# A change to a kernel

A Trainium2 kernel in raw Bass. Each change is traced through the code before it is run; then its result is given, and at the end why.

## The inputs

From the reference program:

~~~python
D_MODEL = 1024
BATCH = 1
SEQ = 2048
DEPTH = 1
DEC_BATCH = 8
DEC_SEQ = 16
PAST_LEN = 4096
CHUNK = 64
POOL_WINDOWS = (2, 4, 8, 16)
POOL_PAST = max(POOL_WINDOWS) - 1
POOL_WIDTH = D_MODEL // 4
POOL_GROUP = POOL_WIDTH // len(POOL_WINDOWS)
CONV_WIDTH = 3 * D_MODEL // 8
CONV_K = 31
SCONV_WIDTH = D_MODEL - POOL_WIDTH - CONV_WIDTH
SCONV_K = 3
MIX_WIDTH = POOL_WIDTH + CONV_WIDTH + SCONV_WIDTH
IN_WIDTH = POOL_WIDTH + 2 * CONV_WIDTH + 3 * SCONV_WIDTH
D_FF = -(-8 * D_MODEL // (3 * 256)) * 256
EPS = 1e-6
kernel_name = 'hybrid_pool_conv_streaming_step'
_drawn_inputs = setup_inputs
def setup_inputs(seed: int = 0) -> dict:
    key = jax.random.key(seed)
    ks = jax.random.split(key, 25)
    f32 = jnp.float32
    def nrm(k, shape, s):
        return jax.random.normal(k, shape, f32) * s
    D = D_MODEL
    return {
        'x_prompt': nrm(ks[0], (BATCH, SEQ, D), 1.0),
        'x_sample': nrm(ks[1], (DEC_BATCH, DEC_SEQ, D), 1.0),
        'c_prompt': nrm(ks[2], (BATCH, D), 1.0),
        'c_sample': nrm(ks[3], (DEC_BATCH, D), 1.0),
        'state_pool': nrm(ks[4], (DEPTH, DEC_BATCH, POOL_PAST, POOL_WIDTH), 1.0),
        'state_conv': nrm(ks[5], (DEPTH, DEC_BATCH, CONV_K - 1, CONV_WIDTH), 0.5),
        'state_sconv': nrm(ks[6], (DEPTH, DEC_BATCH, SCONV_K - 1, SCONV_WIDTH), 1.0),
        'w_ada': nrm(ks[7], (DEPTH, D, 6 * D), 0.5 * D ** -0.5),
        'b_ada': nrm(ks[8], (DEPTH, 6 * D), 0.02),
        'g_pre_mix': 1.0 + nrm(ks[9], (DEPTH, D), 0.05),
        'g_post_mix': 1.0 + nrm(ks[10], (DEPTH, D), 0.05),
        'g_pre_ffn': 1.0 + nrm(ks[11], (DEPTH, D), 0.05),
        'g_post_ffn': 1.0 + nrm(ks[12], (DEPTH, D), 0.05),
        'w_in': nrm(ks[13], (DEPTH, D, IN_WIDTH), D ** -0.5),
        'w_pool': nrm(ks[14], (DEPTH, len(POOL_WINDOWS), POOL_GROUP, POOL_GROUP), POOL_GROUP ** -0.5),
        's_pool': 1.0 + nrm(ks[15], (DEPTH, POOL_WIDTH), 0.05),
        'w_dw': nrm(ks[16], (DEPTH, CONV_K, CONV_WIDTH), CONV_K ** -0.5),
        'b_dw': nrm(ks[17], (DEPTH, CONV_WIDTH), 0.02),
        'ln_g': 1.0 + nrm(ks[18], (DEPTH, CONV_WIDTH), 0.05),
        'ln_b': nrm(ks[19], (DEPTH, CONV_WIDTH), 0.02),
        'w_sc': nrm(ks[20], (DEPTH, SCONV_K, SCONV_WIDTH), SCONV_K ** -0.5),
        'w_out': nrm(ks[21], (DEPTH, MIX_WIDTH, D), MIX_WIDTH ** -0.5),
        'w_gate': nrm(ks[22], (DEPTH, D, D_FF), D ** -0.5),
        'w_up': nrm(ks[23], (DEPTH, D, D_FF), D ** -0.5),
        'w_down': nrm(ks[24], (DEPTH, D_FF, D), D_FF ** -0.5),
    }
def setup_inputs(seed=0):
    import zlib
    import numpy as np
    out = dict(_drawn_inputs(seed))
    spreads = {}
    factors = {'g_post_mix': 3.474,
     'g_pre_ffn': 2.9,
     'g_post_ffn': 4.042,
     's_pool': 7.748,
     'b_dw': 8.0,
     'ln_g': 7.315,
     'ln_b': 37.401}
    for name, (base, spread) in spreads.items():
        noise = np.random.default_rng([zlib.crc32(name.encode()), seed]).standard_normal(out[name].shape)
        drawn = base * np.exp(spread * noise) if base else spread * noise
        out[name] = __import__('jax').numpy.asarray(drawn.astype(out[name].dtype))
    for name, factor in factors.items():
        out[name] = (out[name] * factor).astype(out[name].dtype)
    return out
~~~

## The kernel

This version passes the check below. Parts that the changes do not touch are left out, as marked.

~~~python
from contextlib import ExitStack
import concourse.bass as bass
from concourse import mybir
F32 = mybir.dt.float32
F32R = mybir.dt.float32r
BF16 = mybir.dt.bfloat16
ALU = mybir.AluOpType
ACT = mybir.ActivationFunctionType
P = 128
D = 1024
KD = D // P
T_SAMPLE, T_PROMPT = 128, 2048
SEQS, STEPS = 8, 16
TILES = (T_SAMPLE + T_PROMPT) // P
TB = 3
# ... lines 16 to 19 left out
N = TB * P
RUNS = NT[0] * P // STEPS
EPS = 1e-6
ALIGN, OPERAND = 64, 1024
ROWS = 1 + SEQS
C_PAD, STRIPS = 32, 4
BIAS = C_PAD * (STRIPS - 1) + ROWS
MOD_K = BIAS + 1
WINDOWS = (2, 4, 8, 16)
PAST = max(WINDOWS) - 1
NPOOL, NCONV, NSC = 2, 3, 3
TAPS, STAPS = 31, 3
HIST, SHIST = TAPS - 1, STAPS - 1
# ... lines 33 to 35 left out
NF = FF // P
ORDER = [("a", 0), ("g", 0), ("a", 1), ("g", 1), ("a", 2), ("g", 2), ("h", 0), ("c", 0), ("b", 0),
         ("h", 1), ("c", 1), ("b", 1), ("h", 2), ("c", 2), ("b", 2), ("x", 0), ("x", 1)]
NIN = len(ORDER)
# ... lines 40 to 43 left out
HIGH = {("h", 0): ("c", 0), ("h", 1): ("c", 1), ("h", 2): ("c", 2),
        ("a", 0): ("b", 1), ("a", 1): ("b", 2), ("a", 2): ("b", 0)}
NY1 = NPOOL + NSC
# ... lines 47 to 59 stand in the diff
        STREAM += [("in", c_ + 1, j_) for j_ in range(0 if c_ else EARLY, NIN)]
    if c_:
        STREAM += [("dn", c_ - 1, k_) for k_ in range(NF)]
    STREAM += [("gu", c_, m_, i_) for m_ in range(NF) for i_ in range(2)]
STREAM += [("dn", NB - 1, k_) for k_ in range(NF)]
TOTAL = len(STREAM)
UNIT = {key: n for n, key in enumerate(STREAM)}
SPLITS = []
for key_ in STREAM:
    SPLITS.append((SPLITS[-1] if SPLITS else 0) + (key_[0] != "ada"))
NORMS = [("M", 0), ("M", 1), ("F", 0)]
RES = [("mix", 0)]
for c_ in range(1, NB):
    if c_ + 1 < NB:
        NORMS.append(("M", c_ + 1))
    NORMS.append(("F", c_))
    RES += [("mix", c_), ("ffn", c_ - 1)]
# ... lines 77 to 88 stand in the diff
E_FOLD = E_CNT + NPOOL * PAST
E_END = E_FOLD + ROWS + 1
Q_G1, Q_G2, Q_SP, Q_WDW, Q_BDW, Q_LG, Q_LB, Q_WSC = 0, 8, 16, 18, 18 + 93, 114, 117, 120
# ... lines 92 to 94 left out
        self.sem, self.n = sem, 0
# ... lines 96 to 116 left out
def evac_count(b, j):
    return NIN * b + j + 1
def ff_count(b, m):
    return NF * b + m + 1
def stage(b, i):
    return 4 * b + i + 1
def build(nc, x_all, c_all, consts, consts_a, cols, gpost, b_ada, w_ada, w_mix, w_pool, w_gu, w_dn,
          st_pool, st_conv, st_sconv, y_all, o_pool_p, o_conv_p, o_sconv_p,
          o_pool_s, o_conv_s, o_sconv_s, x1_all):
    ctx = ExitStack()
    with ctx:
        def sb(name, shape, dt=F32, scope=ctx, align=ALIGN):
            return scope.enter_context(nc.sbuf_tensor(name, shape, dt, align_bytes=align))
# ... lines 130 to 135 stand in the diff
            raw = sb("raw", [P, RING, D], scope=under, align=OPERAND)
        wlo = sb("wlo", [P, RING, D], F32R, align=OPERAND)
        with ExitStack() as under:
            pr = sb("pr", [P, 15, N], scope=under, align=OPERAND)
        y_pr = sb("y_pr", [P, 15, N], F32R, align=OPERAND)
        with ExitStack() as under:
            wsum = sb("wsum", [P, 2, WSUM], scope=under, align=OPERAND)
        y_ws = sb("y_ws", [P, 2, WSUM], F32R, align=OPERAND)
        con = sb("con", [P, C_END])
        con_a = sb("con_a", [P, E_END])
        col = sb("col", [P, Q_END])
        shsc = sb("shsc", [P, 4, KD, ROWS])
        gate1 = sb("gate1", [P, D])
        gate2 = sb("gate2", [P, D])
# ... lines 150 to 163 left out
        with ExitStack() as under:
            mod = sb("mod", [MOD_K, 3, D], scope=under)
            xa_s = sb("xa_s", [P, NPOOL, SEQS, PAST + STEPS], scope=under)
            u_s = sb("u_s", [P, NCONV, RUNS, HIST + STEPS], scope=under)
            su_s = sb("su_s", [P, NSC, RUNS, SHIST + STEPS], scope=under)
# ... lines 169 to 173 left out
        g_hi = sb("g_hi", [P, G_RING, N], F32R, align=OPERAND)
        g_lo = sb("g_lo", [P, G_RING, N], F32R, align=OPERAND)
        ps = ctx.enter_context(nc.psum_tensor("ps", [P, 8, 512], F32))
        ident = con[:, C_ID:C_ID + P]
        eps = con[:, C_EPS:C_EPS + 1]
        ones = con_a[:, E_ONES:E_ONES + P]
        c_landed = sem("c_landed")
        const_landed = sem("const_landed")
        gpost_landed = sem("gpost_landed")
# ... lines 183 to 188 stand in the diff
        stored = sem("stored")
        states_stored = sem("states_stored")
        pad_zeroed = sem("pad_zeroed")
# ... lines 192 to 194 left out
        ada_read = sem("ada_read")
        cols_full = sem("cols_full")
        mod_ready = sem("mod_ready")
        gates_full = sem("gates_full")
        gates_made = sem("gates_made")
        w_hi = sem("w_hi")
        w_lo = sem("w_lo")
        w_used = sem("w_used")
# ... lines 203 to 210 left out
        evac_done = sem("evac_done")
# ... lines 212 to 214 left out
        stage_full = sem("stage_full")
        stage_read = sem("stage_read")
# ... lines 217 to 236 left out
        pool_step = sem("pool_step")
        x_v = x_all.rearrange("(n p) d -> p n d", p=P)
        x1_v = x1_all.rearrange("(n p) d -> p n d", p=P)
# ... lines 240 to 245 stand in the diff
            return pr[:, SLOT[kind] + j, :]
        def y_low(i):
            kind, j = Y[i]
# ... lines 249 to 256 left out
        def bank_pair(bank):
            return ps[:, bank:bank + 2, :].rearrange("p a n -> p (a n)")
# ... lines 259 to 262 left out
        def _(sp):
            def source(n):
                key = STREAM[n]
                if key[0] == "ada":
                    return w_ada[key[1]]
                if key[0] == "in":
                    return w_mix[key[2]]
                if key[0] == "out":
                    return w_mix[NIN + key[2]]
                if key[0] == "gu":
                    return w_gu[2 * key[2] + key[3]]
                return w_dn[key[2]]
            def load(*key):
# ... lines 276 to 281 stand in the diff
                    sp.dma_start(xt[:, t, :], x_v[:, T0[b] + t, :]).then_inc(x_landed, 16)
            def load_res(src, b):
                for t in range(NT[b]):
                    sp.dma_start(xr[:, t, :], src[:, T0[b] + t, :]).then_inc(res_landed, 16)
            def store(dst, kind, b):
                sp.wait_ge(res_tiles, res_all(RES.index((kind, b))))
                sp.dma_start(dst[:, T0[b]:T0[b] + NT[b], :], xr[:, 0:NT[b], :]).then_inc(stored, 16)
# ... lines 289 to 330 stand in the diff
                sp.wait_ge(pooled_ready, NPOOL * (b + 1))
                sp.wait_ge(yc_ready, NSC * (b + 1))
                n = NT[b] * P
                for src, dst in (((xa[:, :, n:n + PAST], o_pool_p), (u[:, :, n:n + HIST], o_conv_p),
                                  (su[:, :, n:n + SHIST], o_sconv_p)) if last else
                                 ((xa_s[:, :, :, :], o_pool_s), (u_s[:, :, 0:SEQS, :], o_conv_s),
                                  (su_s[:, :, 0:SEQS, :], o_sconv_s))):
                    sp.dma_start(dst, src).then_inc(states_stored, 16)
            for c in range(NB):
                for k in range(NMIX):
                    load("out", c, k)
                if c + 1 < NB:
                    for j in range(0 if c else EARLY, NIN):
# ... lines 344 to 348 left out
                        if j == 15 and c:
                            wait_stored("mix", c)
                            sp.wait_ge(xn_ready, norm("F", c) + 1)
                            load_res(x1_v, c - 1)
                if c:
                    for k in range(NF):
# ... lines 355 to 357 left out
                        if c == NB - 1 and k == 14:
                            wait_stored("mix", c)
                            sp.wait_ge(xn_ready, norm("F", c) + 1)
                            load_res(x1_v, c - 1)
                for m in range(NF):
                    for i in range(2):
                        load("gu", c, m, i)
                    if m == 4 and c + 2 < NB:
                        sp.wait_ge(t_full, KD * (norm("F", c) + 1))
                        if c:
                            sp.wait_ge(res_tiles, res_all(RES.index(("ffn", c - 1))))
# ... lines 369 to 371 left out
                    if m == 9:
                        if c:
                            wait_stored("ffn", c - 1)
                        else:
                            wait_stored("mix", 0)
                            sp.wait_ge(xn_ready, norm("F", 0) + 1)
# ... lines 378 to 383 left out
            for t in tile_order(r):
                sp.wait_ge(res_tiles, res_tile(r, t))
                sp.dma_start(y_v[:, T0[NB - 1] + t, :], xr[:, t, :]).then_inc(stored, 16)
            sp.wait_ge(states_stored, 16 * 6)
            sp.wait_ge(stored, 16 * (len(RES) - 1 + NT[NB - 1]))
        @block.tensor
        def _(pe):
            def mm(out, lhsT, rhs, start, stop):
                return nc.tensor.matmul(out, lhsT, rhs, start=start, stop=stop, skip_group_check=True)
            def wait_split(n):
# ... lines 394 to 417 stand in the diff
                        o = (i * KD + k) * (ROWS + 1)
# ... lines 419 to 428 stand in the diff
                    pe.wait_ge(xn_ready, q + 1)
                if k >= 2:
                    pe.wait_ge(t_read, KD * q + k - 1)
                for t in range(NT[NORMS[q][1]]):
                    last = nc.tensor.transpose(ps[:, k % 2, t * P:(t + 1) * P], xt[:, t, k * P:(k + 1) * P], ident)
                last.then_inc(t_full, 1)
            def by_columns(n, out, q, w, wait_h):
                s = n % RING
                w_h, w_l = chan(whi[:, s, :]), chan(wlo[:, s, :])
                for k in range(KD):
# ... lines 439 to 442 left out
                    last = mm(out, w_l[:, k, :], h_hi[:, k, 0:w], False, k == KD - 1)
                last.then_inc(w_used, 1)
            def project(b, j):
                n, q, w = UNIT["in", b, j], norm("M", b), NT[b] * P
                if j >= 2:
                    pe.wait_ge(evac_done, evac_count(b, j - 2))
                elif b == 1:
                    pe.wait_ge(t_read, KD * (q + 1))
                else:
                    pe.wait_ge(t_read, KD * q + KD - 1 + j)
                wait_split(n)
                by_columns(n, ps[:, j % 2, 0:w], q, w, j == 0)
            def by_rows(r, tiles, units, before=None):
                for t in tiles:
                    for n, high, low, first, end, parts, count in units:
                        s, c, bank = n % RING, slice(t * P, (t + 1) * P), sum_bank(r, t)
                        if first and before is not None:
                            before(t)
                        if t == tiles[0]:
                            pe.wait_ge(parts, count)
                            wait_split(n)
                        for st, mv, one, two in ((high, whi, first, False), (high, wlo, False, False),
                                                 (low, whi, False, end)):
                            for h in range(2):
                                w = slice(512 * h, 512 * h + 512)
                                last = mm(ps[:, bank + h, :], st[:, c], mv[:, s, w], one, two)
                        if t == tiles[-1]:
                            last.then_inc(w_used, 1)
                        elif end and r == len(RES) - 1:
# ... lines 472 to 479 stand in the diff
                    if c and t == TB - 1:
                        pe.wait_ge(silu_ready, ff_count(c - 1, NF - 1))
                        pe.wait_ge(g_ready, ff_count(c - 1, NF - 1))
                    elif c == NB - 1 and t == 0:
                        pe.wait_ge(silu_ready, ff_count(c - 1, NF - 2))
                        pe.wait_ge(g_ready, ff_count(c - 1, NF - 2))
                by_rows(r, range(NT[c]), [(n, y_high(k), y_low(k), k == 0, k == NMIX - 1, y_lo_ready, NMIX * c + k + 1)],
                        before)
            def down(b, ks):
                r, units = RES.index(("ffn", b)), []
                for k in ks:
                    at = NF * b + k
                    units.append((UNIT["dn", b, k], g_hi[:, at % G_RING, :], g_lo[:, at % G_RING, :], k == 0, k == NF - 1,
# ... lines 493 to 500 left out
            def gate_up(b, m):
                q, w = norm("F", b), NT[b] * P
                for i in range(2):
# ... lines 504 to 508 left out
                    elif i == 0:
                        pe.wait_ge(mix_read, res_tile(RES.index(("ffn", b - 1)), NT[b - 1] - 1) if b else res_all(0))
                    wait_split(n)
                    by_columns(n, ps[:, gu_bank(m, i), 0:w], q, w, m == 0 and i == 0)
            def statistics(b, i):
                w = NT[b] * P
                out = ps[:, 2 + i, 0:w]
                if i < NPOOL:
# ... lines 517 to 523 stand in the diff
                    pe.wait_ge(z_summed, b)
                    last = mm(out, ones, pslot("g", 2)[:, 0:w], True, True)
                elif b:
                    pe.wait_ge(zsq_summed, b)
                    last = mm(out, ones, pslot("b", 0)[:, 0:w], True, True)
                elif i == 2:
                    pe.wait_ge(z_ready, NCONV * (b + 1))
                    for j in range(NCONV):
                        last = mm(out, ones, pslot("a", j)[:, 0:w], j == 0, j == NCONV - 1)
                else:
                    pe.wait_ge(zsq_ready, NCONV * (b + 1))
                    for j in range(NCONV):
# ... lines 536 to 583 stand in the diff
                    if 0 < c < NB - 1:
                        for ch in CHUNKS_AFTER.get(k, []):
                            if ch == 0:
                                pe.wait_ge(silu_ready, ff_count(c - 1, NF - 2))
                                pe.wait_ge(g_ready, ff_count(c - 1, NF - 2))
                            transposes(norm("M", c + 1), ch)
# ... lines 590 to 595 stand in the diff
                        transposes(norm("F", 0), ch)
                else:
                    for k in range(NF):
                        if c < NB - 1 or k >= G_RING:
                            down(c - 1, [k])
                        elif k == 0:
                            down(c - 1, range(G_RING))
                        ch = (k - 6) // 2
                        if k >= 6 and k % 2 == 0 and ch < KD:
                            if ch == 0 and c + 1 < NB:
                                pe.wait_ge(evac_done, evac_count(c + 1, NIN - 1))
# ... lines 607 to 619 left out
        def _(act):
            own = Steps(act_step)
            def high(n):
                s = n % RING
                act.wait_ge(w_landed[s], landed(n))
                nc.scalar.activation(whi[:, s, :], raw[:, s, :], ACT.Copy).then_inc(w_hi, 1)
            def ahead(*key):
                n = UNIT[key] + LEAD
                if n < TOTAL and STREAM[n][0] != "ada":
                    high(n)
            def x_square(q, t):
                kind, b = NORMS[q]
                if kind == "M":
                    if t == 0:
                        act.wait_ge(x_landed, 16 * (loads_before_norm(q) + NT[b]))
                    src = xt[:, t, :]
                else:
                    act.wait_ge(res_tiles, res_tile(RES.index(("mix", b)), t))
                    src = xr[:, t, :]
# ... lines 639 to 643 left out
            def x_normalise(q, t):
# ... lines 645 to 649 left out
                src = xt if kind == "M" else xr
# ... lines 651 to 653 left out
            def mix_squares(kind, b):
                r = RES.index((kind, b))
                for i, t in enumerate(tile_order(r)):
                    if r == len(RES) - 1 and i < NT[b] - 1:
                        act.wait_ge(tile_done, i + 1)
                    else:
                        act.wait_ge(w_used, UNIT[("out", b, NMIX - 1) if kind == "mix" else ("dn", b, NF - 1)] + 1)
# ... lines 661 to 664 left out
            def modulate(q, k):
                kind, b = NORMS[q]
                ph, w, c0 = int(kind == "F"), NT[b] * P, P if b == 0 else 0
                if k == 0:
                    act.wait_ge(mod_ready, 2 + 2 * ph)
                act.wait_ge(t_full, KD * q + k + 1)
                if KD * q + k >= 2:
                    act.wait_ge(h_lo_ready, KD * q + k - 1)
                if b == 0:
                    act.wait_ge(sample_mod, KD * ph + k + 1)
                nc.scalar.activation(h_f[:, k % 2, c0:w], ps[:, k % 2, c0:w], ACT.Identity,
                                     scale=shsc[:, 2 * ph + 1, k, 0:1], bias=shsc[:, 2 * ph, k, 0:1])\
                    .then_inc(t_read, 1)
            def h_split(q, k):
                w = NT[NORMS[q][1]] * P
                act.wait_ge(t_read, KD * q + k + 1)
                nc.scalar.activation(h_hi[:, k, 0:w], h_f[:, k % 2, 0:w], ACT.Copy).then_inc(h_hi_ready, 1)
            def evacuate(b, j):
                kind, c = ORDER[j]
                w = NT[b] * P
                act.wait_ge(w_used, UNIT["in", b, j] + 1)
                src = ps[:, j % 2, 0:w]
                if kind != "x":
                    dst = early[:, j, :] if b == 1 and j < EARLY else pslot(kind, c)[:, 0:w]
                    i = nc.scalar.activation(dst, src, ACT.Sigmoid if kind == "g" else ACT.Copy)
                elif b == 0:
                    act.wait_ge(state_landed, 48)
                    own.step(nc.scalar.activation(
                        xa_s[:, c, :, PAST:], src[:, 0:P].rearrange("p (s t) -> p s t", s=SEQS), ACT.Copy))
                    i = nc.scalar.activation(xa[:, c, PAST:PAST + w - P], src[:, P:], ACT.Copy)
                else:
                    i = nc.scalar.activation(xa[:, c, PAST:PAST + w], src, ACT.Copy)
                i.then_inc(evac_done, 1)
            def pooled_out(b, c):
                w = NT[b] * P
                act.wait_ge(stage_full, stage(b, c))
                nc.scalar.activation(pslot("g", c)[:, 0:w], ps[:, 2 + c, 0:w], ACT.Copy,
                                     scale=col[:, Q_SP + c:Q_SP + c + 1]).then_inc(stage_read, 1)
            def mean_out(b):
                w = NT[b] * P
                act.wait_ge(stage_full, stage(b, 2))
                nc.scalar.activation(pslot("g", 2)[:, 0:w], ps[:, 4, 0:w], ACT.Copy, scale=1.0 / (NCONV * P))\
                    .then_inc(stage_read, 1)
# ... lines 708 to 712 left out
            def var_out(b):
                w = NT[b] * P
                act.wait_ge(stage_full, stage(b, 3))
                r, v = pslot("b", 0)[:, 0:w], pslot("g", 2)[:, 0:w]
                nc.scalar.activation(v, ps[:, 5, 0:w], ACT.Identity, scale=1.0 / (NCONV * P), bias=eps)\
                    .then_inc(stage_read, 1)
                act.wait_ge(stage_read, stage(b, 3))
# ... lines 720 to 722 left out
            def y_split(b, i):
                kind, c = Y[i]
                w = NT[b] * P
                if kind == "g":
                    act.wait_ge(stage_read, stage(b, c))
# ... lines 728 to 732 left out
                nc.scalar.activation(y_high(i)[:, 0:w], pslot(kind, c)[:, 0:w], ACT.Copy).then_inc(y_hi_ready, 1)
# ... lines 734 to 742 left out
            def hidden_high(b, k):
                at = NF * b + k
                act.wait_ge(g_ready, at + 1)
                if at >= G_RING:
                    b0, k0 = divmod(at - G_RING, NF)
                    act.wait_ge(w_used, UNIT["dn", b0, k0] + 1)
                w = NT[b] * P
                nc.scalar.activation(g_hi[:, at % G_RING, 0:w], g_f[:, k, 0:w], ACT.Copy).then_inc(g_hi_ready, 1)
            act.wait_ge(c_landed, 16)
# ... lines 752 to 761 stand in the diff
            for t in range(NT[0]):
# ... lines 763 to 813 stand in the diff
                    if 0 < c < NB - 1:
                        for ch in CHUNKS_AFTER.get(k, []):
                            modulate(norm("M", c + 1), ch)
                            h_split(norm("M", c + 1), ch)
                    elif c and k >= NMIX - G_RING:
                        hidden_high(c - 1, k - (NMIX - G_RING))
                if c + 1 < NB:
                    j0 = 0 if c else EARLY
                    for j in range(j0, NIN):
# ... lines 823 to 855 left out
                for m in range(NF):
# ... lines 857 to 860 left out
                    act.wait_ge(w_used, UNIT["gu", c, m, 0] + 1)
# ... lines 862 to 895 left out
        def _(pool):
            steps = Steps(pool_step)
            def rstd(ssq, out, t0, t1, done):
                w, n = slice(t0, t1), t1 - t0
                at = steps.step(nc.gpsimd.tensor_tensor(ssq[:, w], ssq[:, w], con[:, C_EPS:C_EPS + n], ALU.add))
# ... lines 901 to 941 left out
        def _(dve):
# ... lines 943 to 950 left out
            def low(n):
                s = n % RING
                dve.wait_ge(w_hi, SPLITS[n])
                tt(wlo[:, s, :], raw[:, s, :], whi[:, s, :].bitcast(F32), ALU.subtract).then_inc(w_lo, 1)
            def ahead(*key):
                n = UNIT[key] + LEAD
                if n < TOTAL and STREAM[n][0] != "ada":
                    low(n)
            def columns(i, bank):
                dve.wait_ge(cols_full, i + 1)
                src = ps[:, bank, 0:2 * KD * (ROWS + 1)].rearrange("p (n m) -> p n m", m=ROWS + 1)
                dst = shsc[:, 2 * i:2 * i + 2, :, :].rearrange("p i k r -> p (i k) r")
                after(own.step(nc.vector.tensor_copy(dst, src[:, :, 0:ROWS])))
                tt(dst, dst, src[:, :, ROWS:ROWS + 1].to_broadcast([P, 2 * KD, ROWS]), ALU.add).then_inc(mod_ready, 1)
                g0 = (Q_G1, Q_G2)[i]
                dve.wait_ge(mod_ready, (1, 3)[i])
                stt(shsc[:, 2 * i + 1, :, :], shsc[:, 2 * i + 1, :, :], 1.0,
                    col[:, g0:g0 + KD].unsqueeze(2).to_broadcast([P, KD, ROWS]), ALU.add, ALU.mult)\
                    .then_inc(mod_ready, 1)
            def gate(i, bank):
                dve.wait_ge(gates_full, i + 1)
                src = ps[:, bank:bank + 2, :].rearrange("p a n -> p (a n)")
                dst, by = ((gate1_first, gate1), (gate1, gate1), (gate2_first, gate2), (gate2, gate2))[i]
                tt(dst[:, :], src, by[:, :], ALU.mult).then_inc(gates_made, 1)
# ... lines 975 to 987 left out
            def h_rest(q, k):
                w = NT[NORMS[q][1]] * P
                dve.wait_ge(h_hi_ready, KD * q + k + 1)
                tt(h_lo[:, k, 0:w], h_f[:, k % 2, 0:w], h_hi[:, k, 0:w].bitcast(F32), ALU.subtract)\
                    .then_inc(h_lo_ready, 1)
# ... lines 993 to 1185 left out
            def advance(mixer, count):
                for _ in range(count):
                    next(mixer, None)
# ... lines 1189 to 1196 left out
            def sum_z(b):
                dve.wait_ge(z_ready, NCONV * (b + 1))
                dve.wait_ge(evac_done, evac_count(b, NIN - 1))
# ... lines 1200 to 1203 left out
            def centre(b):
                w = NT[b] * P
                dve.wait_ge(stage_read, stage(b, 2))
# ... lines 1207 to 1224 left out
                    z = pslot("a", j)[:, 0:w]
                    tt(z, z, r, ALU.mult).then_inc(zn_ready, 1)
            for zero in (xa[:, :, 0:PAST], u_s[:, :, SEQS, 0:HIST], u_s[:, :, SEQS + 1, 0:HIST - STEPS],
# ... lines 1228 to 1283 stand in the diff
                    if c == 0:
                        advance(mixer, IN_OUT)
                    if 0 < c < NB - 1:
                        for ch in CHUNKS_AFTER.get(k, []):
                            h_rest(norm("M", c + 1), ch)
                    elif c and k >= NMIX - G_RING:
                        hidden_low(c - 1, k - (NMIX - G_RING))
                if c:
                    mixer = mixing(c + 1) if c + 1 < NB else None
                if c + 1 < NB:
                    j0 = 0 if c else EARLY
                    for j in range(j0, NIN):
# ... lines 1296 to 1301 stand in the diff
                        if c and j >= NIN - 2:
                            hidden_low(c - 1, j - (NIN - 2))
                if c == 0:
                    modulate_samples(norm("F", 0), 0)
                    for ch in range(KD):
                        if ch + 1 < KD:
                            modulate_samples(norm("F", 0), ch + 1)
                        h_rest(norm("F", 0), ch)
# ... lines 1310 to 1321 left out
                for m in range(NF):
# ... lines 1323 to 1346 left out
                    dve.wait_ge(w_used, UNIT["gu", c, m, 1] + 1)
                    tt(g_f[:, m, 0:w], ps[:, gu_bank(m, 1), 0:w], s_buf[:, m % 2, 0:w], ALU.mult).then_inc(g_ready, 1)
# ... lines 1349 to 1356 left out
def kernel(x_prompt, x_sample, c_prompt, c_sample, state_pool, state_conv, state_sconv,
# ... lines 1358 to 1391 left out
    gpost = np.concatenate([np.asarray(g_post_mix), np.asarray(g_post_ffn)])
# ... lines 1393 to 1405 left out
    ins = dict(x_all=x_all, c_all=c_all, consts=consts, consts_a=consts_a, cols=cols, gpost=gpost,
               b_ada=np.asarray(b_ada).reshape(1, 6, D), w_ada=wa, w_mix=w_mix, w_pool=np.asarray(w_pool)[0], w_gu=w_gu, w_dn=w_dn,
               st_pool=state_cols(np.asarray(state_pool)[0]), st_conv=state_cols(np.asarray(state_conv)[0]),
               st_sconv=state_cols(np.asarray(state_sconv)[0]))
# ... lines 1410 to 1414 left out
    aps = [nc.dram_tensor(f"in_{k}", v.shape, F32, kind="ExternalInput").ap() for k, v in ins.items()]
    aps += [nc.dram_tensor(f"out_{k}", s, F32, kind="ExternalOutput").ap() for k, s in outs.items()]
    aps.append(nc.dram_tensor("x1_all", (TILES * P, D), F32, kind="Internal").ap())
# ... lines 1418 to 1426 left out
~~~

## The check

Each version is built for the chip and then run in the instruction-level simulator with its race detector on. The run must end, and the outputs must be finite and agree with the reference within bounds. A version can fail by a data race, a semaphore race, a deadlock, NaN or inf, wrong values, a read of memory that it has not written, or a refusal by the build. The simulator fills memory that was never written with NaN and refuses most reads of bytes that still belong to an earlier tile.

## Change 1, to the kernel above

~~~diff
--- before.py
+++ after.py
@@ -47,13 +47,26 @@
 RING = 6
 G_RING = 3
 LEAD = 4
-ADA_SHIFT, ADA_HEAD, ADA_ALL = 2 * KD, 3 * KD, 6 * KD
 EARLY = 6
-STREAM = [("ada", n) for n in range(ADA_HEAD)]
+PRE = 2 * KD
+PART_READ = {part: n for n, part in enumerate((0, 1, 3, 4, 2, 5))}
+PART_ROW = (0, 1, 2, 0, 1, 0)
+FOUR_IN = {5: 6, 8: 7, 11: 8, 14: 9}
+FOUR_BETWEEN = (4, 5)
+FOUR_EARLY = {1: 10, 3: 11}
+def four(q):
+    return range(STRIPS * q, STRIPS * q + STRIPS)
+STREAM = []
 for j_ in range(NIN):
     STREAM.append(("in", 0, j_))
-STREAM += [("ada", n) for n in range(ADA_HEAD, ADA_ALL)]
-STREAM += [("in", 1, j_) for j_ in range(EARLY)]
+    if j_ in FOUR_IN:
+        STREAM += [("ada", n) for n in four(FOUR_IN[j_])]
+for q_ in FOUR_BETWEEN:
+    STREAM += [("ada", n) for n in four(q_)]
+for j_ in range(EARLY):
+    STREAM.append(("in", 1, j_))
+    if j_ in FOUR_EARLY:
+        STREAM += [("ada", n) for n in four(FOUR_EARLY[j_])]
 for c_ in range(NB):
     STREAM += [("out", c_, k_) for k_ in range(NMIX)]
     if c_ + 1 < NB:
@@ -77,12 +90,12 @@
 RES.append(("ffn", NB - 1))
 CHUNKS_AFTER = {0: [0, 1], 1: [2], 2: [3], 3: [4], 4: [5], 5: [6], 6: [7]}
 STATS_AT = [14, 8, 8, 8, 8]
-IN_FIRST, IN_ADA, IN_OUT = 4, 4, 2
+IN_FIRST, IN_FOUR, IN_BETWEEN, IN_EARLY, IN_OUT = 4, 2, 3, 6, 2
 IN_PROJ = [None, (6, 4), (5, 3), (5, 3), (5, 3), (5, 3)]
 IN_DOWN = 3
 IN_GATE_UP = [5, 5, 5, 5, 5]
 HEAD = 8
-ADA_PAIR = (0, 1, 0, 1, 2, 0)
+ADA_PAIR = (0, 1, 0, 0, 1, 1)
 C_ID, C_EPS, C_NHALF = 0, P, P + TB
 C_END = C_NHALF + TB
 E_ONES, E_SELP, E_SELS, E_CNT = 0, P, 2 * P, 3 * P
@@ -130,6 +143,8 @@
         def sem(name):
             return ctx.enter_context(nc.semaphore(name))
         whi = sb("whi", [P, RING, D], F32R, align=OPERAND)
+        with ExitStack() as under:
+            h_pre = sb("h_pre", [P, 2 * TB, D], scope=under, align=OPERAND)
         h_hi = sb("h_hi", [P, KD, N], F32R, align=OPERAND)
         h_lo = sb("h_lo", [P, KD, N], F32R, align=OPERAND)
         with ExitStack() as under:
@@ -183,6 +198,8 @@
         bias_landed = [sem(f"bias_landed{i}") for i in range(3)]
         state_landed = sem("state_landed")
         w_pool_landed = sem("w_pool_landed")
+        pre_landed = [sem(f"pre_landed{i}") for i in range(PRE)]
+        pre_used = sem("pre_used")
         w_landed = [sem(f"w_landed{i}") for i in range(RING)]
         x_landed = sem("x_landed")
         res_landed = sem("res_landed")
@@ -240,6 +257,14 @@
         y_v = y_all.rearrange("(n p) d -> p n d", p=P)
         def landed(n):
             return 16 * (n // RING + 1)
+        def pre(i):
+            if i < RING:
+                return raw[:, i, :]
+            i -= RING
+            if i < 2 * TB:
+                return h_pre[:, i, :]
+            i -= 2 * TB
+            return pr[:, :, :].rearrange("p s n -> p (s n)")[:, i * D:(i + 1) * D]
         def chan(ap):
             return ap.rearrange("p (k m) -> p k m", k=KD)
         def pslot(kind, j):
@@ -276,6 +301,8 @@
                 n = UNIT[key]
                 if n >= RING:
                     sp.wait_ge(w_used, n - RING + 1)
+                else:
+                    sp.wait_ge(pre_used, n + 1)
                 sp.dma_start(raw[:, n % RING, :], source(n)).then_inc(w_landed[n % RING], 16)
             def load_x(b):
                 for t in range(NT[b]):
@@ -289,42 +316,51 @@
             def wait_stored(kind, b):
                 sp.wait_ge(stored, 16 * (RES.index((kind, b)) + 1))
             sp.dma_start(c_sb[:, :, :], c_all).then_inc(c_landed, 16)
-            for n in range(RING):
-                load("ada", n)
+            for i in range(STRIPS):
+                sp.dma_start(pre(i), w_ada[i]).then_inc(pre_landed[i], 16)
             load_x(0)
             sp.dma_start(con[:, :], consts).then_inc(const_landed, 16)
             sp.dma_start(col[:, :], cols).then_inc(const_landed, 16)
             sp.dma_start(mod[BIAS:MOD_K, :, :], b_ada[:, 0:3]).then_inc(bias_landed[0], 16)
             sp.dma_start(con_a[:, :], consts_a).then_inc(const_landed, 16)
-            for n in range(RING, ADA_HEAD):
-                load("ada", n)
-            sp.dma_start(u_s[:, :, 0:SEQS, :], st_conv).then_inc(state_landed, 16)
-            sp.dma_start(su_s[:, :, 0:SEQS, :], st_sconv).then_inc(state_landed, 16)
-            sp.dma_start(xa_s[:, :, :, :], st_pool).then_inc(state_landed, 16)
+            for i in range(STRIPS, PRE):
+                sp.dma_start(pre(i), w_ada[i]).then_inc(pre_landed[i], 16)
             for j in range(NIN):
                 load("in", 0, j)
-                if j == 2:
+                if j == 3:
+                    sp.dma_start(u_s[:, :, 0:SEQS, :], st_conv).then_inc(state_landed, 16)
+                    sp.dma_start(su_s[:, :, 0:SEQS, :], st_sconv).then_inc(state_landed, 16)
+                    sp.dma_start(xa_s[:, :, :, :], st_pool).then_inc(state_landed, 16)
+                if j == RING - 1:
                     sp.wait_ge(t_full, KD)
                     load_x(1)
-                if j == 4:
+                if j == 8:
                     sp.wait_ge(cols_full, 1)
                     sp.dma_start(mod[BIAS:MOD_K, 0:2, :], b_ada[:, 3:5]).then_inc(bias_landed[1], 16)
-                    for i, dst in enumerate((gate1, gate2)):
-                        sp.dma_start(dst[:, :], gpost[i:i + 1, :].to_broadcast([P, D])).then_inc(gpost_landed, 16)
-                if j == 6:
+                if j == 11:
                     sp.wait_ge(w_pool_zeroed, 1)
                     for g in range(len(WINDOWS)):
                         h = 64 * (g % 2)
                         sp.dma_start(w_pl[h:h + 64, g // 2, h:h + 64], w_pool[g]).then_inc(w_pool_landed, 16)
-                if j == 10:
-                    load_res(x_v, 0)
-            for n in range(ADA_HEAD, ADA_ALL):
-                load("ada", n)
-                if n == 5 * KD:
-                    sp.wait_ge(gates_full, 2)
-                    sp.dma_start(mod[BIAS:MOD_K, 2:3, :], b_ada[:, 5:6]).then_inc(bias_landed[2], 16)
+                if j == 14:
+                    for i, dst in enumerate((gate1, gate2)):
+                        sp.dma_start(dst[:, :], gpost[i:i + 1, :].to_broadcast([P, D])).then_inc(gpost_landed, 16)
+                if j in FOUR_IN:
+                    for n in four(FOUR_IN[j]):
+                        load("ada", n)
+            for q in FOUR_BETWEEN:
+                for n in four(q):
+                    load("ada", n)
             for j in range(EARLY):
                 load("in", 1, j)
+                if j == 1:
+                    sp.wait_ge(cols_full, 2)
+                    sp.dma_start(mod[BIAS:MOD_K, 0:1, :], b_ada[:, 5:6]).then_inc(bias_landed[2], 16)
+                if j in FOUR_EARLY:
+                    for n in four(FOUR_EARLY[j]):
+                        load("ada", n)
+                if j == EARLY - 1:
+                    load_res(x_v, 0)
             def store_states(last):
                 b = NB - 1 if last else 0
                 sp.wait_ge(z_ready, NCONV * (b + 1))
@@ -394,24 +430,23 @@
                 pe.wait_ge(w_lo, SPLITS[n])
             def ada_units(q):
                 g, k0 = STRIPS * q // KD, STRIPS * q % KD
-                if k0 == 0 and g in (2, 3):
-                    pe.wait_ge(ada_read, g - 1)
-                elif k0 == 0 and g == 4:
-                    pe.wait_ge(mod_ready, 2)
-                    pe.wait_ge(gates_made, 1)
-                elif k0 == 0 and g == 5:
-                    pe.wait_ge(ada_read, 3)
-                    pe.wait_ge(gates_made, 2)
+                if k0 == 0 and g > 1:
+                    pe.wait_ge(ada_read, PART_READ[g] - 1)
                 for h in range(2):
                     for i in range(STRIPS):
-                        n, strip = UNIT["ada", STRIPS * q + i], C_PAD * i
+                        at, strip = STRIPS * q + i, C_PAD * i
+                        if at < PRE:
+                            src, there, count, used = pre(at), pre_landed[at], 16, pre_used
+                        else:
+                            n = UNIT["ada", at]
+                            src, there, count, used = raw[:, n % RING, :], w_landed[n % RING], landed(n), w_used
                         if h == 0:
-                            pe.wait_ge(w_landed[n % RING], landed(n))
+                            pe.wait_ge(there, count)
                         last = nc.tensor.matmul(ps[strip:strip + C_PAD, 2 + 2 * ADA_PAIR[g] + h, :], c_s[:, k0 + i, :],
-                                                raw[:, n % RING, 512 * h:512 * h + 512], start=k0 == 0,
+                                                src[:, 512 * h:512 * h + 512], start=k0 == 0,
                                                 stop=k0 + STRIPS == KD, tile_position=(0, strip), skip_group_check=True)
                         if h:
-                            last.then_inc(w_used, 1)
+                            last.then_inc(used, 1)
             def ada_columns(bank):
                 for i in range(2):
                     for k in range(KD):
@@ -419,10 +454,15 @@
                         last = mm(ps[:, bank, o:o + ROWS + 1], mod[:, i, k * P:(k + 1) * P],
                                   con_a[0:MOD_K, E_FOLD:E_FOLD + ROWS + 1], True, True)
                 last.then_inc(cols_full, 1)
-            def gate_rows(i, bank):
-                e = E_SELP if i % 2 else E_SELS
+            def gate_rows(i):
+                e, row = E_SELP if i % 2 else E_SELS, PART_ROW[5 if i >= 2 else 2]
+                pe.wait_ge(ada_read, PART_READ[5 if i >= 2 else 2] + 1)
+                if i:
+                    pe.wait_ge(gates_made, i)
+                else:
+                    pe.wait_ge(mod_ready, 4)
                 for h in range(2):
-                    last = mm(ps[:, bank + h, :], con_a[0:MOD_K, e:e + P], mod[:, 2, 512 * h:512 * h + 512], True, True)
+                    last = mm(ps[:, 6 + h, :], con_a[0:MOD_K, e:e + P], mod[:, row, 512 * h:512 * h + 512], True, True)
                 last.then_inc(gates_full, 1)
             def transposes(q, k):
                 if k == 0:
@@ -472,8 +512,6 @@
                             last.then_inc(tile_done, 1)
             def mix_out(c, k):
                 n, r = UNIT["out", c, k], RES.index(("mix", c))
-                if k == 0 and c == 0:
-                    pe.wait_ge(gates_made, 4)
                 def before(t):
                     if r and t < NT[RES[r - 1][1]]:
                         pe.wait_ge(mix_read, res_tile(r - 1, t))
@@ -517,7 +555,6 @@
                     if b == 0 and i == 0:
                         pe.wait_ge(w_pool_landed, 16 * len(WINDOWS))
                         pe.wait_ge(ada_read, 6)
-                        pe.wait_ge(mod_ready, 4)
                     pe.wait_ge(pooled_ready, NPOOL * b + i + 1)
                     last = mm(out, w_pl[:, i, :], pslot("g", i)[:, 0:w], True, True)
                 elif b and i == 2:
@@ -536,48 +573,47 @@
                         last = mm(out, ones, pslot("b", j)[:, 0:w], j == 0, j == NCONV - 1)
                 last.then_inc(stage_full, 1)
             pe.wait_ge(c_ready, 1)
-            for q in range(ADA_SHIFT // STRIPS):
+            for q in range(3):
                 ada_units(q)
             pe.wait_ge(const_landed, 48)
             transposes(0, 0)
             transposes(0, 1)
-            ada_units(4)
+            ada_units(3)
             pe.wait_ge(bias_landed[0], 16)
             pe.wait_ge(ada_read, 2)
             ada_columns(6)
             for k in range(2, KD):
                 transposes(0, k)
-            ada_units(5)
             for j in range(NIN):
                 project(0, j)
-            pe.wait_ge(ada_read, 3)
-            gate_rows(0, 6)
-            for q in range(ADA_HEAD // STRIPS, ADA_ALL // STRIPS):
-                ada_units(q)
-                if q == 6:
-                    pe.wait_ge(evac_done, evac_count(0, NIN - 1))
-                if q < 10:
-                    transposes(1, 2 * (q - 6))
-                    transposes(1, 2 * (q - 6) + 1)
-                if q == 7:
-                    gate_rows(1, 2)
-                if q == 10:
-                    pe.wait_ge(bias_landed[1], 16)
-                    pe.wait_ge(ada_read, 5)
-                    ada_columns(4)
+                if j in FOUR_IN:
+                    ada_units(FOUR_IN[j])
+            pe.wait_ge(evac_done, evac_count(0, NIN - 1))
+            transposes(1, 0)
+            transposes(1, 1)
+            ada_units(FOUR_BETWEEN[0])
+            for k in range(2, 5):
+                transposes(1, k)
+            pe.wait_ge(bias_landed[1], 16)
+            pe.wait_ge(ada_read, 4)
+            ada_columns(7)
+            for k in range(5, KD - 1):
+                transposes(1, k)
+            ada_units(FOUR_BETWEEN[1])
+            transposes(1, KD - 1)
+            project(1, 0)
+            project(1, 1)
+            ada_units(FOUR_EARLY[1])
+            project(1, 2)
+            project(1, 3)
+            ada_units(FOUR_EARLY[3])
             for i in range(3):
                 statistics(0, i)
-            project(1, 0)
-            project(1, 1)
+            project(1, 4)
+            gate_rows(0)
             statistics(0, 3)
-            project(1, 2)
-            pe.wait_ge(bias_landed[2], 16)
-            gate_rows(2, 6)
-            project(1, 3)
-            pe.wait_ge(gates_made, 3)
-            gate_rows(3, 6)
-            project(1, 4)
             project(1, 5)
+            gate_rows(1)
             for c in range(NB):
                 for k in range(NMIX):
                     mix_out(c, k)
@@ -590,6 +626,11 @@
                 if c + 1 < NB:
                     for j in range(0 if c else EARLY, NIN):
                         project(c + 1, j)
+                        if c == 0 and j == EARLY + 1:
+                            pe.wait_ge(bias_landed[2], 16)
+                            gate_rows(2)
+                        elif c == 0 and j == EARLY + 5:
+                            gate_rows(3)
                 if c == 0:
                     pe.wait_ge(evac_done, evac_count(1, NIN - 1))
                     for ch in range(KD):
@@ -752,10 +793,13 @@
             act.wait_ge(pad_zeroed, 1)
             nc.scalar.activation(c_s[:, :, 0:ROWS], c_sb[:, :, :], ACT.Silu).then_inc(c_ready, 1)
             def ada_out(g):
-                act.wait_ge(w_used, UNIT["ada", KD * g + KD - 1] + 1)
-                if g >= 3:
-                    act.wait_ge(*((gates_full, 2) if g == 5 else (cols_full, 1)))
-                nc.scalar.activation(mod[0:BIAS, g % 3, :], bank_pair(2 + 2 * ADA_PAIR[g])[0:BIAS, :], ACT.Copy)\
+                if g < 2:
+                    act.wait_ge(pre_used, KD * g + KD)
+                else:
+                    act.wait_ge(w_used, UNIT["ada", KD * g + KD - 1] + 1)
+                if g > 2:
+                    act.wait_ge(cols_full, 2 if g == 5 else 1)
+                nc.scalar.activation(mod[0:BIAS, PART_ROW[g], :], bank_pair(2 + 2 * ADA_PAIR[g])[0:BIAS, :], ACT.Copy)\
                     .then_inc(ada_read, 1)
             for t in range(NT[0]):
                 x_square(0, t)
@@ -763,51 +807,52 @@
                 x_normalise(0, t)
             ada_out(0)
             ada_out(1)
+            for n in range(LEAD):
+                high(n)
             for k in range(KD):
                 modulate(0, k)
                 h_split(0, k)
-                if k == 3:
-                    for i in range(ADA_SHIFT + 5):
-                        ahead("ada", i)
-                elif k == 5:
-                    ahead("ada", ADA_SHIFT + 5)
-            ahead("ada", ADA_HEAD - 2)
-            ahead("ada", ADA_HEAD - 1)
+                if k >= KD - 2:
+                    high(LEAD + k - (KD - 2))
             for j in range(NIN):
-                ahead("in", 0, j)
+                if j >= RING - LEAD:
+                    ahead("in", 0, j)
                 evacuate(0, j)
-                if j == 2:
-                    ada_out(2)
                 if j == 8:
                     for t in range(NT[1]):
                         x_square(1, t)
                 if j == 10:
                     for t in range(NT[1]):
                         x_normalise(1, t)
-            for i in range(ADA_HEAD, ADA_ALL):
-                ahead("ada", i)
-                if i < 5 * KD and i % 2:
-                    modulate(1, (i - ADA_HEAD) // 2)
-                    h_split(1, (i - ADA_HEAD) // 2)
-                if i % KD == KD - 1:
-                    ada_out(i // KD)
+                if j in FOUR_IN:
+                    for n in four(FOUR_IN[j]):
+                        ahead("ada", n)
+                    if FOUR_IN[j] % 2:
+                        ada_out(FOUR_IN[j] // 2)
+            for k in range(KD):
+                ahead("ada", STRIPS * FOUR_BETWEEN[0] + k)
+                modulate(1, k)
+                h_split(1, k)
+            ada_out(FOUR_BETWEEN[1] // 2)
+            for j in range(EARLY - 2):
+                ahead("in", 1, j)
+                evacuate(1, j)
+                if j in FOUR_EARLY:
+                    for n in four(FOUR_EARLY[j]):
+                        ahead("ada", n)
+            ada_out(FOUR_EARLY[3] // 2)
             for c in range(NPOOL):
                 pooled_out(0, c)
             mean_out(0)
             for i in range(NY1):
                 y_split(0, i)
-            ahead("in", 1, 0)
-            evacuate(1, 0)
+            ahead("in", 1, EARLY - 2)
+            evacuate(1, EARLY - 2)
             centred_squares(0)
-            ahead("in", 1, 1)
-            evacuate(1, 1)
             var_out(0)
-            ahead("in", 1, 2)
-            evacuate(1, 2)
+            ahead("in", 1, EARLY - 1)
+            evacuate(1, EARLY - 1)
             conformer_out(0)
-            for j in range(3, EARLY):
-                ahead("in", 1, j)
-                evacuate(1, j)
             for c in range(NB):
                 for k in range(NMIX):
                     ahead("out", c, k)
@@ -1228,56 +1273,54 @@
                          su_s[:, :, SEQS, 0:SHIST]):
                 nc.vector.memset(zero, 0.0).then_inc(hist_zeroed, 1)
             dve.wait_ge(const_landed, 48)
+            for n in range(3):
+                low(n)
             columns(0, 6)
             modulate_samples(0, 0)
             for k in range(KD):
                 if k + 1 < KD:
                     modulate_samples(0, k + 1)
                 h_rest(0, k)
-                if k == 4:
-                    for i in range(ADA_SHIFT + 5):
-                        ahead("ada", i)
-                elif k == 6:
-                    ahead("ada", ADA_SHIFT + 5)
+                if k == 5:
+                    low(3)
+            for n in range(LEAD, RING):
+                low(n)
             dve.wait_ge(hist_zeroed, 4)
             dve.wait_ge(state_landed, 48)
             mixer = mixing(0)
-            ahead("ada", ADA_HEAD - 2)
-            ahead("ada", ADA_HEAD - 1)
             for j in range(NIN):
-                ahead("in", 0, j)
-                if j >= 2:
+                if j >= RING - LEAD:
+                    ahead("in", 0, j)
                     advance(mixer, IN_FIRST)
-            for i in range(ADA_HEAD, 5 * KD + 4):
-                ahead("ada", i)
-                if i == ADA_HEAD:
-                    dve.wait_ge(gpost_landed, 32)
-                    gate(0, 6)
-                elif i == 4 * KD:
-                    gate(1, 2)
-                advance(mixer, IN_ADA)
-                if i < 5 * KD and i % 2:
-                    h_rest(1, (i - ADA_HEAD) // 2)
-            columns(1, 4)
+                if j in FOUR_IN:
+                    for n in four(FOUR_IN[j]):
+                        ahead("ada", n)
+                        advance(mixer, IN_FOUR)
+            for k in range(KD):
+                ahead("ada", STRIPS * FOUR_BETWEEN[0] + k)
+                advance(mixer, IN_BETWEEN)
+                h_rest(1, k)
+                if k == 5:
+                    columns(1, 7)
+            for j in range(EARLY - 2):
+                ahead("in", 1, j)
+                advance(mixer, IN_EARLY)
+                if j in FOUR_EARLY:
+                    for n in four(FOUR_EARLY[j]):
+                        ahead("ada", n)
+                        advance(mixer, IN_FOUR)
             finish(mixer)
-            ahead("ada", ADA_ALL - 4)
-            ahead("ada", ADA_ALL - 3)
             centre(0)
-            ahead("ada", ADA_ALL - 2)
             y_rest(0, 0, NY1)
-            ahead("ada", ADA_ALL - 1)
-            ahead("in", 1, 0)
+            ahead("in", 1, EARLY - 2)
             mixer = mixing(1)
-            advance(mixer, 5)
+            advance(mixer, 3)
+            dve.wait_ge(gpost_landed, 32)
+            gate(0, 6)
             normalise(0)
-            ahead("in", 1, 1)
-            gate(2, 6)
-            ahead("in", 1, 2)
-            ahead("in", 1, 3)
+            ahead("in", 1, EARLY - 1)
+            gate(1, 6)
             y_rest(0, NY1, NMIX)
-            ahead("in", 1, 4)
-            gate(3, 6)
-            ahead("in", 1, 5)
             for c in range(NB):
                 for k in range(NMIX):
                     ahead("out", c, k)
@@ -1296,6 +1339,8 @@
                         ahead("in", c + 1, j)
                         if j == j0 + 1:
                             residual("mix", c)
+                        if c == 0 and j in (j0 + 2, j0 + 6):
+                            gate(2 + (j - j0) // 6, 6)
                         first, count = IN_PROJ[c + 1]
                         if j >= first and j != j0 + 1:
                             advance(mixer, count)
~~~

### Trace

1. The diff in order.
 - Constants: `STREAM` now starts with ("in",0,j) and interleaves ada fours 6–9, 4, 5, 10, 11; `PRE` is 16; `ADA_PAIR`, `PART_ROW`, `PART_READ` and the advance counts change.
 - `h_pre` is put under `h_hi`/`h_lo`; `pre_landed`, `pre_used` and `pre(i)` are added.
 - SP: loads 0–15 become pre loads; state, bias, pool-weight, gpost and residual loads move.
 - PE: `ada_units`, `gate_rows` (bank 6); the gates wait leaves `mix_out`, a `mod_ready` wait leaves `statistics`; a new prologue order; gates 2 and 3 move into project(1,·).
 - ACT: `ada_out` waits and rows, order of highs.
 - DVE: order of lows, columns and gates.

2. Space and views. `h_pre` has 6·1024·4 = 24576 bytes; `h_hi` and `h_lo` have 8·384·4 = 12288 each, together the same. The four parts in `pr` take 4096 of 5760 elements. No growth.

3. Could the pre data be overwritten too soon? `h_pre` holds i = 6..11, read by `ada_units(1)` and `(2)`. `h_split(0,0)` writes `h_hi` after `t_read`, after `t_full` from `transposes(0,0)`, which PE issues after `for q in range(3)`. The Trainium skill (TensorE page) states that matmuls complete in program order, so these reads are over. `pr` parts 12..15 are read by `ada_units(3)`; the first `evacuate(0,0)` waits for `w_used` 1 from project(0,0), later on PE. Raw slots 0..5: `sp.wait_ge(pre_used, n + 1)`, incremented by the h=1 matmul of strip n. Each strip waits for its own `pre_landed[i]` at 16. All are ordered.

4. Ring arithmetic. Units: in 0–5 are 0–5, ada 24–27 are 6–9, in 6–8 are 10–12; in(0,16) is 32; four(4) is 33–36, four(5) 37–40, in(1,0) 41, in(1,1) 42, four(10) 43–46. `w_landed` counts only ring loads, so `landed(0)` = 16 holds. PE consumes in exactly this order, so `w_used` matches the unit numbers. Highs: 0..3, then 4 and 5 at k = 6, 7, then `ahead` from unit 2 (giving 6) through every unit. On DVE: lows 0..2, 3 at k = 5, 4 and 5, then the same. Neither skips a split, so `SPLITS` agrees.

5. PSUM pairs. Parts 0,3,2 use banks 2–3 and parts 1,4,5 use 4–5. Read order is 0,1,3,4,2,5, and the wait is `PART_READ[g] - 1`: part 3 waits for 1 (part 0 read), part 4 for 2, part 2 for 3, part 5 for 4. Each names the pair's preceding reader. ACT calls `ada_out` 0,1, then 3 at j=8, 4 at j=14, 2 after the between loop, 5 after the early loop: the same order. `statistics(0,0)` in banks 2–5 keeps `ada_read` 6; the dropped `mod_ready` guarded bank 4, while columns now use bank 7.

6. Rows of `mod`. Rows 0 and 1 hold parts 0,1 until `cols_full` 1, which parts 3,4 and the bias DMA await. Row 0 takes part 5 after `cols_full` 2, as does its bias. Row 2 keeps part 2 and its first bias for `gate_rows(0)` and `(1)`. `gate_rows(0)` waits for `ada_read` 5, `gate_rows(2)` for 6 and `bias_landed[2]`. Every row is written before its read.

7. Does the new order deadlock? SP at in(1,1): load 42 waits for `w_used` 37, met by `ada_units(4)`; then `cols_full` 2 needs transposes up to (1,4), which need ACT's modulate(1,2) only, and `ada_read` 4 from j=14. ACT at k=4 and 5 needs loads 41 and 42, available by then. The early SP wait on `t_full` 8 stands after in 0–5 and the states are issued, so highs 4 and 5 and `state_landed` 48 do not hang on it.

8. The statistics stretch. PE waits in `statistics(0,0..2)` for DVE's `finish`; DVE's lows for in(1,4) and in(1,5) were issued while the four(11) units passed, so project(1,4) can follow. `gate_rows(0)` waits for `mod_ready` 4, given at k=5 of the between loop. `gate(0,6)` then needs only `gates_full` 1; `gate_rows(1)` needs `gates_made` 1. `statistics(0,3)` needs ACT's squares after evacuate(1,4), whose project PE issued earlier. No cycle. The body of `mixing` is left out, so its waits against the new advance counts cannot be run.

9. Is the lost `gates_made` 4 missed by mix_out(0)? `sum_bank` is left out. Printed hints put the tile of index 2 on the odd gate/up banks (`t == TB - 1` waits for NF-1), and statistics use 2–5. The printed guard `t < NT[RES[r - 1][1]]` suggests a first block shorter than `TB`; two tiles then need four banks, consistent with 2–5. Bank pair 6–7 appears free for r = 0, though the formula is not printed. Even if block 0's sums wanted it, k = 0 would show a conflict only with `gate(1,6)`; no printed line establishes that.

10. Does `residual("mix", 0)` at j = 7 see `gate1`? DVE writes it in `gate(1,6)` before `y_rest(0, NY1, NMIX)`, whose `y_lo_ready` PE awaits in `mix_out`. The Trainium skill calls VectorE strict FIFO, yet says its drain does not make a read-after-write safe; here later DVE completions pass through PE and `w_used` before the sums the residual uses, which carries the order.

11. Gates 2 and 3. DVE index: j=8 gives 2, j=12 gives 2+6//6 = 3. PE issues rows 2 after project(1,7), rows 3 after project(1,11), the latter awaiting `gates_made` 3 from DVE's j=8. Is bank 6–7 released before odd `gate_up(0,·)`? Its `wait_split` needs lows that DVE issues after `gate(3,6)`, so the read is complete. `mod` shares space with later tiles under left-out lines; the gate/up products come after PE has read row 0. `gpost_landed` 32 precedes gate 0.

12. What remains is unseen: `early`'s neighbours, `sum_bank`, `mixing`. The riskiest new access is `h_hi` over `h_pre`, closed by PE order through `transposes(0,0)`; next is bank 6 for the late gates, closed by `gates_made` and the later lows. The printed lines point to a pass.

Verdict before the run: it passes the check (chance of passing: 80 in 100).

### Result

The version failed with a data race.

~~~text
PsumBankConflict: PSUM bank conflict (core 0): PE WRITE(ps) and the earlier Activation READ(ps) both use PSUM bank 5, partitions 0-31, and nothing orders them: the earlier instruction is Activation instruction #111 and engine PE is only synchronized with Activation instructions through #110.
Prior Instruction I-15323 : ACT Activation wait:S[stage_full]>=4 out=[dt.float32@pr_set+1920:[[5760, 128], [1, 256]]] in=[dt.float32@ps_set+2560:[[4096, 128], [1, 256]], dt.float32@con_set+128:[[134, 128], [1, 1]], 0.0026041666666666665, 0] func=ActivationFunctionType.Identity  update:S[stage_read]++1
Current Instruction I-2249 :  PE Matmult out=[dt.float32@ps_set+2560:[[4096, 128], [1, 512]]] in=[dt.float32r@whi_set+1536:[[6144, 128], [1, 512]], dt.float32r@y_pr_set+3584:[[5760, 128], [1, 128]]] start_tensor_calc=True stop_tensor_calc=False tile_size=(128, 128) tile_position=(0, 0) 
~~~

## Trying a fix

The prior instruction, ACT #111, waits for `stage_full` 4 and reads `ps` from 2560 = 5·512, 256 columns: `var_out(0)` on bank 5. The current one, I-2249, writes bank 5 from `whi` 1536 (slot 1, half 1) and `y_pr` 3584 = 9·384+128: `mix_out(0, 0)`, tile 1, h = 1, unit 55. PE is ordered only through ACT #110. `y_lo_ready` 1 and the split of unit 55 can both be met before `var_out(0)`. The change removed `pe.wait_ge(gates_made, 4)` from `mix_out`; that wait likely covered this read too, since the old `gate(3, 6)` followed `normalise(0)` on DVE. The repair must order `var_out(0)`'s PSUM read before the first sums. `stage_read` 4 names exactly that read and the earlier statistics reads, without bringing the late gates back. Bank 6 already has its `gates_made` waits.

~~~diff
--- before.py
+++ after.py
@@ -513,4 +513,6 @@
             def mix_out(c, k):
                 n, r = UNIT["out", c, k], RES.index(("mix", c))
+                if k == 0 and c == 0:
+                    pe.wait_ge(stage_read, stage(0, 3))
                 def before(t):
                     if r and t < NT[RES[r - 1][1]]:
~~~

`var_out(0)` gives the fourth `stage_read` with the bank 5 read itself, so PE writes banks 4 and 5 only after it. It needs `statistics(0, 3)`, already issued on PE, so no cycle arises. A fifth increment needs a later PE statistics matmul, so the count cannot race. The remaining risk is an order elsewhere that `gates_made` 4 also supplied, in left-out lines such as `sum_bank` or tiles placed over others. Chance of passing: 77 in 100.

The patched version passed the check.

The run bears out that `var_out(0)`'s unordered read was the fault and that `stage_read` 4 orders it. The patched version was not run on a chip. The patch cures the fault, but stands before tile 0 too, and the message shows only tile 1 on the bank that `var_out(0)` reads. If the left-out `sum_bank` puts tile 0 of the first block on banks 2 and 3, that tile needs only `stage_read` 2, and the wait for 4 could stand in `before(t)` at t = 1. The late gates stay as changed.

## Why change 1 failed

The deciding rule is in the Trainium skill's PSUM page: a TensorE write and a ScalarE read must not meet in one bank and quadrant. A second order on the old path protected the bank: `evacuate(1, 2)` came after `var_out(0)` on ACT, and `project(1, 4)` waited for it. On a chip this can raise `PSUM_COLLISION` with wrong reads, so harm is possible there.

The trace in hindsight. Step 9 failed. It placed the sums, "consistent with 2–5", then asked only about pair 6–7, where k = 0 "would show a conflict only with `gate(1,6)`". The question was too narrow, and the implied answer, that the lost wait is not missed, is false: banks 4 and 5 are the ones `mean_out` and `var_out` read, and step 8 had looked at `statistics(0,3)` only for a deadlock.

The placement was within reach of the printed lines. `TILES` is 17, and six blocks (`IN_PROJ` has six entries) of at most three leave one block of two, which the guard in step 9 suggests is the first, hence four banks. Banks 0–1 serve the projections and 6–7 the late gates, which have no `mix_read` wait, so 2–5 are the likely rest, though `sum_bank` itself is not printed. Listing what the removed `pe.wait_ge(gates_made, 4)` carried, and noting that `evacuate(1, EARLY - 1)` after `var_out(0)` is awaited by no projection before `mix_out`, would have shown the gap.

Step 5 checked bank reuse for the ada parts, the columns and the statistics but not for the first sums. The closing step's "point to a pass" rested on this.

To carry over. When a change removes a wait or reorders evacuations, list every PSUM read that the old wait or the old order covered. Then find, for the next matmul into each of those banks, an order, direct or through other engines, that puts it after the last read.
